# A change to a kernel

A Trainium2 kernel in raw Bass. Each change is traced through the code before it is run; then its result is given, and at the end why.

## The inputs

From the reference program:

~~~python
D_MODEL = 1024
BATCH = 1
SEQ = 1024
DEPTH = 2
DEC_BATCH = 8
DEC_SEQ = 8
PAST_LEN = 2048
PAGE_SIZE = 128
F32 = jnp.float32
N_EVEN = (DEPTH + 1) // 2
N_ODD = DEPTH // 2
GLA_HEADS = 4
GLA_DK = 64
GLA_DV = 128
GLA_GATE_RANK = 16
GLA_TAU = 16.0
GLA_CHUNK = 16
DSA_HEADS = 8
DSA_KV_HEADS = 2
DSA_GROUP = DSA_HEADS // DSA_KV_HEADS
HEAD_DIM = 64
IDX_HEADS = 8
IDX_DIM = 64
DSA_TOPK = 256
DSA_QBLOCK = 128
SWA_HEADS = 16
SWA_KV_HEADS = 4
SWA_GROUP = SWA_HEADS // SWA_KV_HEADS
WINDOW = 128
ROPE_THETA = 150000.0
D_FF = -(-8 * D_MODEL // (3 * 256)) * 256
ALPHA = (2.0 * DEPTH) ** 0.25
BETA = (8.0 * DEPTH) ** -0.25
LN_EPS = 1e-5
RMS_EPS = 1e-6
EVEN_COLS = (GLA_HEADS * GLA_DK, GLA_HEADS * GLA_DK, GLA_HEADS * GLA_DV, GLA_HEADS * GLA_DV, GLA_GATE_RANK,
             DSA_HEADS * HEAD_DIM, DSA_KV_HEADS * HEAD_DIM, DSA_KV_HEADS * HEAD_DIM,
             IDX_HEADS * IDX_DIM, IDX_DIM, IDX_HEADS)
EVEN_MIX = GLA_HEADS * GLA_DV + DSA_HEADS * HEAD_DIM
def setup_inputs(seed: int = 0) -> dict:
    key = jax.random.key(seed)
    ks = iter(jax.random.split(key, 32))
    nrm = lambda shape, scale: jax.random.normal(next(ks), shape, F32) * scale
    n_pages = PAST_LEN // PAGE_SIZE
    n_used = DEC_BATCH * n_pages
    n_pool = n_used + (n_used + 3) // 4
    perm = jax.random.permutation(next(ks), n_pool)
    page_table = perm[:n_used].reshape(DEC_BATCH, n_pages).astype(jnp.int32)
    return {
        "x_prompt": nrm((BATCH, SEQ, D_MODEL), 1.0),
        "x_sample": nrm((DEC_BATCH, DEC_SEQ, D_MODEL), 1.0),
        "cache_k": nrm((N_EVEN, n_pool, PAGE_SIZE, DSA_KV_HEADS, HEAD_DIM), 1.0),
        "cache_v": nrm((N_EVEN, n_pool, PAGE_SIZE, DSA_KV_HEADS, HEAD_DIM), 1.0),
        "cache_idx": nrm((N_EVEN, n_pool, PAGE_SIZE, IDX_DIM), 1.0),
        "state_gla": nrm((N_EVEN, DEC_BATCH, GLA_HEADS, GLA_DK, GLA_DV), 1.0),
        "state_swa_k": nrm((N_ODD, DEC_BATCH, WINDOW, SWA_KV_HEADS, HEAD_DIM), 1.0),
        "state_swa_v": nrm((N_ODD, DEC_BATCH, WINDOW, SWA_KV_HEADS, HEAD_DIM), 1.0),
        "page_table": page_table,
        "w_in_even": nrm((N_EVEN, D_MODEL, sum(EVEN_COLS)), D_MODEL ** -0.5),
        "gla_gate_w2": nrm((N_EVEN, GLA_GATE_RANK, GLA_HEADS * GLA_DK), GLA_GATE_RANK ** -0.5),
        "gla_gate_b": nrm((N_EVEN, GLA_HEADS * GLA_DK), 0.1),
        "gla_norm_g": 1.0 + nrm((N_EVEN, GLA_DV), 0.02),
        "w_out_even": nrm((N_EVEN, EVEN_MIX, D_MODEL), EVEN_MIX ** -0.5 * BETA),
        "w_in_odd": nrm((N_ODD, D_MODEL, sum(ODD_COLS)), D_MODEL ** -0.5),
        "swa_sinks": nrm((N_ODD, SWA_HEADS), 1.0),
        "w_out_odd": nrm((N_ODD, ODD_MIX, D_MODEL), ODD_MIX ** -0.5 * BETA),
        "ffn_w_gu": nrm((DEPTH, D_MODEL, 2 * D_FF), D_MODEL ** -0.5),
        "ffn_w_down": nrm((DEPTH, D_FF, D_MODEL), D_FF ** -0.5 * BETA),
        "ln_g": 1.0 + nrm((DEPTH, 2, D_MODEL), 0.02),
        "ln_b": nrm((DEPTH, 2, D_MODEL), 0.02),
    }
def setup_inputs(seed=0):
    import zlib
    import numpy as np
    out = dict(_drawn_inputs(seed))
    spreads = {}
    factors = {'gla_norm_g': 31.054,
     'swa_sinks': 8.0,
     'cache_k': 4.07,
     'cache_v': 3.288,
     'cache_idx': 3.466}
    for name, (base, spread) in spreads.items():
        noise = np.random.default_rng([zlib.crc32(name.encode()), seed]).standard_normal(out[name].shape)
        drawn = base * np.exp(spread * noise) if base else spread * noise
        out[name] = __import__('jax').numpy.asarray(drawn.astype(out[name].dtype))
    for name, factor in factors.items():
        out[name] = (out[name] * factor).astype(out[name].dtype)
    return out
~~~

## The kernel

This version passes the check below. Parts that the changes do not touch are left out, as marked.

~~~python
from contextlib import ExitStack
import math
import concourse.bass as bass
from concourse import mybir
ALU = mybir.AluOpType
ACT = mybir.ActivationFunctionType
AX_X = mybir.AxisListType.X
F32 = mybir.dt.float32
BF16 = mybir.dt.bfloat16
I32 = mybir.dt.int32
U8 = mybir.dt.uint8
P = 128
# ... lines 13 to 15 left out
NS = DEC_BATCH * DEC_SEQ
# ... lines 17 to 21 left out
GLA_H, DK, DV, TAU = 4, 64, 128, 16.0
HD = 64
W_GQ, W_GK, W_GV, W_GR, W_GG, W_DQ, W_DK, W_DV, W_IQ, W_IK, W_IW, W_END = (
    0, 256, 512, 1024, 1536, 1552, 2064, 2192, 2320, 2832, 2896, 2904)
C_GQ, C_GK, C_GV, C_GR, C_DQ, C_IQ, C_GG, C_DK, C_DV, C_IK, C_IW, C_END = (
# ... lines 27 to 33 left out
def by_group(start):
    return [((g * 2 + kv) * HD, start + (kv * 4 + g) * HD, HD) for g in range(4) for kv in range(2)]
# ... lines 36 to 38 left out
def in_projection(nc, st, x_tile, w, chunks, XT, dest, stores, tag, load_x):
# ... lines 40 to 44 left out
    with ExitStack() as ctx:
# ... lines 46 to 48 left out
        ps = ctx.enter_context(nc.psum_tensor(f"{tag}_ps", [P, 8, 512], F32))
# ... lines 50 to 56 left out
        with nc.Block() as block:
# ... lines 58 to 78 left out
            def _(pe):
                if load_x:
                    for i in range(TILES):
                        r = rows(i)
                        pe.wait_ge(x_in[i % 2], 16 * (i // 2 + 1))
                        for h in range(2):
# ... lines 85 to 87 left out
                            for k in range(4):
                                kk = 4 * h + k
                                last = nc.tensor.transpose(ps[:, j % 8, k * P:k * P + r],
                                                           xbuf[0:r, i % 2, kk * P:(kk + 1) * P], st.ident[0:r, 0:r])
# ... lines 92 to 143 left out
def gla(nc, st, A, C, O, H, Hs):
    NL = 8
    with ExitStack() as ctx:
# ... lines 147 to 164 left out
        ps = ctx.enter_context(nc.psum_tensor("gla_ps", [P, 8, 512], F32))
# ... lines 166 to 192 left out
        with nc.Block() as block:
# ... lines 194 to 214 left out
            def _(pe):
                def front_transposes(i):
# ... lines 217 to 221 left out
                    for p in range(2):
                        nc.tensor.transpose(tr[:, p * P:p * P + r], T[0:r, C_GQ + p * P:C_GQ + (p + 1) * P], st.ident[0:r, 0:r])
                        nc.tensor.transpose(tr[:, (2 + p) * P:(2 + p) * P + r], T[0:r, C_GK + p * P:C_GK + (p + 1) * P], st.ident[0:r, 0:r])
                    nc.tensor.transpose(gg_ps[0:16, 0:r], T[0:r, C_GG:C_GG + 16], st.ident[0:r, 0:r]).then_inc(t_done, 1)
# ... lines 226 to 248 left out
                for i in range(TILES):
# ... lines 250 to 253 left out
                    for p in range(2):
                        last = nc.tensor.transpose(misc[0:r, p * P:(p + 1) * P], kin[:, p, 0:r], st.ident[:, :])
# ... lines 256 to 274 left out
                    for h in range(GLA_H):
# ... lines 276 to 280 left out
                        else:
                            last = nc.tensor.matmul(o_of(h, r), oT[:, h % 2, h // 2, :], st.ident[:, :],
# ... lines 283 to 371 left out
            def _(dve):
# ... lines 373 to 437 left out
                def decay_state(i, state, b):
                    dec = decs[:, i % 2]
                    for h in range(GLA_H):
                        c0 = (h // 2) * 256 + (h % 2) * DV
                        ins = nc.vector.scalar_tensor_tensor(
                            out=state[half(h), h // 2, :], in0=state[half(h), h // 2, :],
                            scalar=dec[half(h), h // 2, b:b + 1], in1=misc[half(h), c0:c0 + DV],
# ... lines 445 to 495 left out
AS = HD ** -0.5
IWS = 512.0 ** -0.5
def dsa_prompt(nc, st, A, C, O, H, Hs, XT):
# ... lines 499 to 527 left out
    with ExitStack() as ctx:
# ... lines 529 to 532 left out
        rel = sb("rel", [P, 4, 512])
# ... lines 534 to 539 left out
        Pb, PT = sb("P", [P, 2, SEQ]), sb("PT", [P, 2, NT, P])
        mx, nm, sm, rs = sb("mx", [P, 2]), sb("nm", [P, 2]), sb("sm", [P, NH]), sb("rs", [P, NH])
        ps = ctx.enter_context(nc.psum_tensor("dsa_ps", [P, 8, 512], F32))
# ... lines 543 to 550 left out
        with nc.Block() as block:
# ... lines 552 to 556 left out
            def _(pe):
                def bank7(u):
# ... lines 559 to 561 left out
                    if u[0] == "iq":
                        for g in range(4):
                            last = nc.tensor.transpose(ps[:, 7, g * P:(g + 1) * P], T[:, C_IQ + g * P:C_IQ + (g + 1) * P], st.ident[:, :])
                    elif u[0] == "keys":
                        nc.tensor.transpose(ps[:, 7, 0:P], T[:, C_DK:C_DK + P], st.ident[:, :])
                        last = nc.tensor.transpose(ps[:, 7, P:2 * P], T[:, C_IK:C_IK + P], st.ident[:, :])
                    elif u[0] == "q":
                        for g in range(4):
                            last = nc.tensor.transpose(ps[:, 7, g * P:(g + 1) * P], T[:, C_DQ + g * P:C_DQ + (g + 1) * P], st.ident[:, :])
# ... lines 571 to 591 left out
                def transpose_probs(i, n):
                    a = i * NH + n
                    pe.wait_ge(e_done, a + 1)
                    for c in range(ptg(i)):
# ... lines 596 to 600 left out
                        for j in range(4 * c, min(4 * c + 4, i + 1)):
                            last = nc.tensor.transpose(ps[:, 4 + gn % 2, (j % 4) * P:(j % 4 + 1) * P],
                                                       Pb[:, a % 2, j * P:(j + 1) * P], st.ident[:, :])
                        last.then_inc(pt_done, 1)
                def values(i, n):
# ... lines 606 to 610 left out
                    for j in range(i + 1):
                        last = nc.tensor.matmul(ps[:, 6, h * HD:(h + 1) * HD], PT[:, a % 2, j, :],
                                                H[:, j, C_DV + kv * HD:C_DV + (kv + 1) * HD],
# ... lines 614 to 618 left out
                for i in range(NT):
# ... lines 620 to 629 left out
                    for k in range(KD):
                        c0 = C_GR + k * P if k < 4 else C_DQ + (k - 4) * P
                        last = nc.tensor.transpose(ps[:, 4 + k // 4, (k % 4) * P:(k % 4 + 1) * P],
                                                   T[:, c0:c0 + P], st.ident[:, :])
# ... lines 634 to 636 left out
            def _(act):
                def bank7(u):
# ... lines 639 to 647 left out
                    else:
# ... lines 649 to 651 left out
                        nc.scalar.activation(rel[:, d % 4, 0:n], ps[:, 7, 0:n], ACT.Relu).then_inc(p7_read, 1)
# ... lines 653 to 679 left out
            def _(dve):
                link = chained(dve, dch)
                dve.wait_ge(cin, 16)
                link(nc.vector.tensor_copy(identb[:, :], st.ident[:, :]))
# ... lines 684 to 686 left out
                def add_dots(u):
# ... lines 688 to 693 left out
                    if h == 0:
                        nc.vector.tensor_scalar(part, rel[:, d % 4, 0:n], iws[:, h:h + 1], None, ALU.mult).then_inc(dots_added, 1)
                    else:
                        dve.wait_ge(dots_added, d)
                        nc.vector.scalar_tensor_tensor(out=part, in0=rel[:, d % 4, 0:n], scalar=iws[:, h:h + 1], in1=part,
# ... lines 699 to 729 left out
                for i in range(NT):
# ... lines 731 to 748 left out
                    for kv in range(2):
                        ins = nc.vector.tensor_tensor(
                            T[:, C_DQ + kv * 256:C_DQ + (kv + 1) * 256].rearrange("p (g d) -> p g d", g=4),
                            ps[:, 6, kv * 256:(kv + 1) * 256].rearrange("p (g d) -> p g d", g=4),
                            rs[:, kv::2].unsqueeze(2).to_broadcast([P, 4, HD]), ALU.mult)
                    ins.then_inc(y_done, 1)
                dve.wait_ge(y_done, NT)
PAGES = 16
PAST = PAGES * P
LK = PAST + DEC_SEQ
CHUNKS = [(0, 512), (512, 512), (1024, 512), (1536, 512), (2048, 8)]
def dsa_sample(nc, st, A, C, O, Hs, XT):
    NB, NP_ = DEC_BATCH, DEC_BATCH // 2
# ... lines 762 to 764 left out
    with ExitStack() as ctx:
        sb = lambda n, s, d=F32: ctx.enter_context(nc.sbuf_tensor(f"smp_{n}", s, d))
        sem = lambda n: st.sem(f"smp_{n}")
        pages = sb("pages", [1, NB * PAGES], I32)
        idxp, ikT = sb("idxp", [P, 2, PAGES, HD]), sb("ikT", [HD, 2, LK])
        iqT, ikn = sb("iqT", [HD, NB, 8, DEC_SEQ]), sb("ikn", [HD, NS])
        rel = sb("rel", [NS, 2, 512])
        iwd = sb("iwd", [NS, NB])
        gat, gw = sb("gat", [NS, NB, NS]), sb("gw", [NS, NB, NS])
        sc, wk, m8 = sb("sc", [NS, LK]), sb("wk", [NS, LK]), sb("m8", [NS, 8])
        bias = sb("bias", [NS, LK], BF16)
        c8 = sb("c8", [NS, 8])
        spf, spb = sb("spf", [NS, NP_, P]), sb("spb", [NS, NP_, P], BF16)
        qz, KnT = sb("qz", [P, NB, 2, 4, DEC_SEQ]), sb("KnT", [P, NS])
        Kp, KT = sb("Kp", [P, 2, PAGES, P]), sb("KT", [P, 2, LK])
        Vp, Vn = sb("Vp", [P, 4, PAGES, P]), sb("Vn", [DEC_SEQ, NB, P])
        Pb, PT = sb("P", [P, LK]), sb("PT", [P, PAGES + 1, P])
        mx, nm, sm, rs = sb("mx", [P, 1]), sb("nm", [P, 1]), sb("sm", [P, 1]), sb("rs", [P, 1])
        yq = sb("yq", [P, NP_, HD])
        ps = ctx.enter_context(nc.psum_tensor("smp_ps", [P, 8, 512], F32))
        flat = ps[:, 0:5, :].rearrange("p b n -> p (b n)")
        cin, pin = sem("const_in"), sem("page_table_in")
        ix_in = [sem("index_pages0"), sem("index_pages1")]
        k_in, v_in = [sem("k_pages0"), sem("k_pages1")], [sem(f"v_pages{k}") for k in range(4)]
        w_out, w_in, vn_in = sem("iw_out"), sem("iw_in"), sem("v_new_in")
        h_t, h_c = sem("heads_transposed"), sem("heads_copied")
        it_done, it_copied = sem("index_transposed"), sem("index_copied")
        dt_done, dt_relu, sum_done = sem("dots"), sem("relu"), sem("summed")
        gw_done, b_done = sem("weights_ready"), sem("bias_ready")
        kt_done, kt_copied = sem("k_transposed"), sem("k_copied")
        s_done, m_done, e_done, pt_done, pt_copied = (sem("scores"), sem("max"), sem("probs"), sem("p_transposed"),
                                                      sem("p_copied"))
        o_done, y_done, y_out, y_in, yt_done, yt_copied = (sem("o"), sem("y"), sem("y_out"), sem("y_in"),
                                                           sem("yT"), sem("yT_copied"))
        dch, ach = sem("dve_step"), sem("act_step")
        zeroed = sem("qz_zeroed")
        def load_pages(eng, b, cache, dst, slot, landed):
            with eng.Fori(0, PAGES) as j:
                page = eng.value_load(pages[0:1, bass.ds(j + b * PAGES, 1)], min_val=0, max_val=n_pool - 1)
                src = cache[bass.ds(page, 1)]
                src = src.rearrange("o p k d -> (o p) (k d)") if len(src.shape) == 4 else src.rearrange("o p d -> (o p) d")
                eng.dma_start(dst[:, slot, bass.ds(j, 1), :].rearrange("p o c -> p (o c)"), src).then_inc(landed, 16)
        with nc.Block() as block:
            @block.sync
            def _(sp):
                sp.dma_start(pages[:, :], A["page_table"].rearrange("(o a) b -> o (a b)", o=1)).then_inc(pin, 16)
                sp.dma_start(scr_w, Hs[0:NS, C_IW:C_IW + 8]).then_inc(w_out, 16)
                for dst, src in ((gat[:, :, :], C["gather"]), (c8[:, :], C["causal8"]), (spf[:, :, :], C["spread"])):
                    sp.dma_start(dst, src).then_inc(cin, 16)
                sp.wait_ge(pin, 16)
                sp.wait_ge(w_out, 16)
                for h in range(8):
                    sp.dma_start(iwd[8 * h:8 * h + 8, :], bass.AP(scr_w.tensor, h, [[8, 8], [64, 8]]),
                                 allow_slow_non_contiguous=True).then_inc(w_in, 16)
                for b in range(NB):
                    sp.dma_start(Vn[:, b, :], Hs[8 * b:8 * b + 8, C_DV:C_DV + P]).then_inc(vn_in, 16)
                for b in range(NB):
                    if b >= 2:
                        sp.wait_ge(it_done, 4 * (b - 1))
                    load_pages(sp, b, A["cache_idx"][0], idxp, b % 2, ix_in[b % 2])
                for b in range(NB):
                    if b >= 2:
                        sp.wait_ge(kt_done, 4 * (b - 1))
                    load_pages(sp, b, A["cache_k"][0], Kp, b % 2, k_in[b % 2])
            @block.gpsimd
            def _(pool):
                pool.wait_ge(pin, 16)
                for b in range(4):
                    load_pages(pool, b, A["cache_v"][0], Vp, b % 4, v_in[b % 4])
                for p in range(NP_):
                    pool.wait_ge(y_done, p + 1)
                    for b2 in range(2):
                        pool.dma_start(bass.AP(scr_y.tensor, (2 * p + b2) * DEC_SEQ * 512, [[HD, 8], [512, DEC_SEQ], [1, HD]]),
                                       yq[64 * b2:64 * b2 + 64, p, :]).then_inc(y_out, 16)
                        if p + 2 < NP_:
                            load_pages(pool, 2 * p + 4 + b2, A["cache_v"][0], Vp, (2 * p + b2) % 4, v_in[(2 * p + b2) % 4])
                pool.wait_ge(y_out, 32 * NP_)
                pool.dma_start(Hs[0:NS, C_DQ:C_DQ + 512], scr_y).then_inc(y_in, 16)
                pool.wait_ge(y_in, 16)
            @block.tensor
            def _(pe):
                I64 = st.ident[0:NS, 0:NS]
                for h in range(8):
                    nc.tensor.transpose(ps[0:HD, 0, h * NS:(h + 1) * NS], Hs[0:NS, C_IQ + h * HD:C_IQ + (h + 1) * HD], I64)
                nc.tensor.transpose(ps[0:HD, 1, 0:NS], Hs[0:NS, C_IK:C_IK + HD], I64)
                nc.tensor.transpose(ps[:, 1, NS:2 * NS], Hs[0:NS, C_DK:C_DK + P], I64)
                for g in range(4):
# ... lines 852 to 884 stand in the diff
                    for q in range(4):
                        g = 4 * b + q
                        if g >= 2:
                            pe.wait_ge(kt_copied, g - 1)
                        for j in range(4):
                            last = nc.tensor.transpose(ps[:, 5 + g % 2, j * P:(j + 1) * P], Kp[:, s, 4 * q + j, :], st.ident[:, :])
                        last.then_inc(kt_done, 1)
                pe.wait_ge(dt_relu, 5 * NB)
                for p in range(NP_):
                    if p >= 1:
                        pe.wait_ge(pt_copied, 5 * p)
                    keys_T(2 * p)
                    keys_T(2 * p + 1)
                    pe.wait_ge(kt_copied, 8 * (p + 1))
                    if p == 0:
                        pe.wait_ge(b_done, 1)
                    else:
                        pe.wait_ge(e_done, p)
                    for c, (c0, n) in enumerate(CHUNKS):
                        nc.tensor.matmul(ps[:, c, 0:n], spb[:, p, :], bias[:, c0:c0 + n], start=True, stop=False)
                        for b2 in range(2):
                            last = nc.tensor.matmul(ps[64 * b2:64 * b2 + 64, c, 0:n],
                                                    qz[:, 2 * p + b2, :, :, :].rearrange("d v g q -> d (v g q)"),
                                                    KT[:, b2, c0:c0 + n], start=False, stop=True)
                    last.then_inc(s_done, 1)
                    pe.wait_ge(e_done, p + 1)
                    for c in range(5):
                        g = 5 * p + c
                        if g >= 2:
                            pe.wait_ge(pt_copied, g - 1)
                        for j in range(4 * c, min(4 * c + 4, PAGES + 1)):
                            n = P if j < PAGES else DEC_SEQ
                            last = nc.tensor.transpose(ps[0:n, 5 + g % 2, (j % 4) * P:(j % 4 + 1) * P],
                                                       Pb[:, j * P:j * P + n], st.ident[:, :])
                        last.then_inc(pt_done, 1)
                    pe.wait_ge(pt_copied, 5 * (p + 1))
                    pe.wait_ge(vn_in, 16 * NB)
                    if p >= 1:
                        pe.wait_ge(y_done, p)
                    for b2 in range(2):
                        vs = (2 * p + b2) % 4
                        pe.wait_ge(v_in[vs], 16 * PAGES * (p // 2 + 1))
                        r = slice(64 * b2, 64 * b2 + 64)
                        for j in range(PAGES):
                            nc.tensor.matmul(ps[r, 7, 0:P], PT[:, j, r], Vp[:, vs, j, :], start=(j == 0), stop=False)
                        last = nc.tensor.matmul(ps[r, 7, 0:P], PT[0:DEC_SEQ, PAGES, r], Vn[:, 2 * p + b2, :], start=False, stop=True)
                    last.then_inc(o_done, 1)
                pe.wait_ge(y_in, 16)
                for k in range(KD):
                    c0 = C_GR + k * P if k < 4 else C_DQ + (k - 4) * P
                    last = nc.tensor.transpose(ps[:, 0, k * NS:(k + 1) * NS], Hs[0:NS, c0:c0 + P], I64)
                last.then_inc(yt_done, 1)
            @block.scalar
            def _(act):
                act.wait_ge(h_t, 1)
                nc.scalar.copy(iqT[:, :, :, :].rearrange("d b h q -> d h b q"),
                               ps[0:HD, 0, :].rearrange("d (h b q) -> d h b q", h=8, b=NB)).then_inc(h_c, 1)
                nc.scalar.copy(ikn[:, :], ps[0:HD, 1, 0:NS]).then_inc(h_c, 1)
                nc.scalar.copy(KnT[:, :], ps[:, 1, NS:2 * NS]).then_inc(h_c, 1)
                act.wait_ge(zeroed, 1)
                for kv in range(2):
                    hf = slice(64 * kv, 64 * kv + 64)
                    nc.scalar.copy(qz[hf, :, kv, :, :].rearrange("d b g q -> d g b q"),
                                   ps[hf, 2, 0:4 * NS].rearrange("d (g b q) -> d g b q", g=4, b=NB)).then_inc(h_c, 1)
                act.wait_ge(h_c, 5)
                for b in range(NB):
                    s = b % 2
                    if b >= 2:
                        act.wait_ge(dt_done, 5 * (b - 1))
                    for q in range(4):
# ... lines 955 to 966 stand in the diff
                        if p >= 1 and b2 == 0:
                            act.wait_ge(s_done, p)
                        for q in range(4):
                            act.wait_ge(kt_done, 4 * b + q + 1)
                            ins = nc.scalar.copy(KT[:, b2, 512 * q:512 * (q + 1)], ps[:, 5 + (4 * b + q) % 2, :])
                            if q == 3:
                                link_kn = nc.scalar.copy(KT[:, b2, PAST:LK], KnT[:, 8 * b:8 * b + 8])
                                link_kn.then_inc(kt_copied, 1)
                            else:
                                ins.then_inc(kt_copied, 1)
                    act.wait_ge(m_done, p + 1)
                    if p >= 1:
                        act.wait_ge(pt_done, 5 * p)
                    nc.scalar.activation(Pb[:, :], flat[:, 0:LK], ACT.Exp, bias=nm[:, 0:1], scale=AS,
                                         accum_out=sm[:, 0:1]).then_inc(e_done, 1)
                act.wait_ge(yt_done, 1)
                nc.scalar.copy(XT[:, :, SEQ:NTOK], ps[:, 0, :].rearrange("p (k t) -> p k t", k=KD)).then_inc(yt_copied, 1)
                act.wait_ge(yt_copied, 1)
            @block.vector
            def _(dve):
                link = chained(dve, dch)
                nc.vector.memset(qz[:, :, :, :, :], 0.0).then_inc(zeroed, 1)
                dve.wait_ge(cin, 48)
                link(nc.vector.tensor_copy(spb[:, :, :], spf[:, :, :]))
                dve.wait_ge(w_in, 128)
                for b in range(NB):
                    link(nc.vector.tensor_scalar(gw[:, b, :], gat[:, b, :], iwd[:, b:b + 1], IWS, ALU.mult, ALU.mult))
                dve.sem_inc(gw_done, 1)
                dve.wait_ge(sum_done, 5 * NB)
                link(nc.vector.tensor_copy(sc[:, 0:PAST], ps[0:NS, 0:4, :].rearrange("p b n -> p (b n)")))
                link(nc.vector.tensor_tensor(sc[:, PAST:LK], ps[0:NS, 4, 0:8], c8[:, :], ALU.add))
                for k in range(TOPK // 8):
                    src = sc if k == 0 else wk
                    link(nc.vector.max(m8[:, :], src[:, :]))
                    link(nc.vector.match_replace(wk[:, :], m8[:, :], src[:, :], TAKEN))
                nc.vector.tensor_scalar(bias[:, :], wk[:, :], -2e38, NEG, ALU.is_ge, ALU.mult).then_inc(b_done, 1)
                for p in range(NP_):
                    dve.wait_ge(s_done, p + 1)
                    link(nc.vector.reduce_max(mx[:, :], flat[:, 0:LK], AX_X))
                    if p >= 1:
                        dve.wait_ge(e_done, p)
                    nc.vector.tensor_scalar(nm[:, :], mx[:, :], -AS, None, ALU.mult).then_inc(m_done, 1)
                    if p >= 1:
                        dve.wait_ge(o_done, p)
                    for c in range(5):
                        g = 5 * p + c
                        dve.wait_ge(pt_done, g + 1)
                        if c < 4:
                            nc.vector.tensor_copy(PT[:, 4 * c:4 * c + 4, :],
                                                  ps[:, 5 + g % 2, :].rearrange("p (a t) -> p a t", a=4)).then_inc(pt_copied, 1)
                        else:
                            nc.vector.tensor_copy(PT[0:DEC_SEQ, PAGES, :], ps[0:DEC_SEQ, 5 + g % 2, 0:P]).then_inc(pt_copied, 1)
                    dve.wait_ge(e_done, p + 1)
                    link(nc.vector.reciprocal(rs[:, :], sm[:, :]))
                    dve.wait_ge(o_done, p + 1)
                    for b2 in range(2):
                        for kv in range(2):
                            r = slice(64 * b2 + 32 * kv, 64 * b2 + 32 * kv + 32)
                            ins = nc.vector.tensor_scalar(yq[r, p, :], ps[r, 7, kv * HD:(kv + 1) * HD], rs[r, 0:1],
                                                          None, ALU.mult)
                    ins.then_inc(y_done, 1)
class LayerNorm:
    def __init__(self, st, ctx, tag, l, which, X, A):
        nc = st.nc
        self.nc, self.X = nc, X
        self.src = [bcast_rows(A["ln_g"][l, which], D), bcast_rows(A["ln_b"][l, which], D)]
        sb = lambda n, s: ctx.enter_context(nc.sbuf_tensor(f"{tag}_{n}", s, F32))
        self.gb, self.stats, self.mv, self.rstd = (sb("gb", [P, 2, D]), sb("stats", [P, 2, 12]), sb("mv", [P, 2, 2]),
                                                   sb("rstd", [P, 2, 1]))
        self.gb_in, self.var_ready, self.std_ready, self.scaled, self.gained, self.norm_done = (
            st.sem(f"{tag}_{n}") for n in ("gb_in", "var_ready", "std_ready", "scaled", "gained", "norm_done"))
    def load(self, eng):
        for k in range(2):
            eng.dma_start(self.gb[:, k, :], self.src[k]).then_inc(self.gb_in, 16)
    def dve_stats(self, i, link):
        r, v, s = rows(i), self.nc.vector, i % 2
        for h in range(2):
            link(v.bn_stats(self.stats[0:r, s, 6 * h:6 * h + 6], self.X[0:r, i, 512 * h:512 * h + 512]))
        link(v.bn_aggr(self.mv[0:r, s, :], self.stats[0:r, s, :]))
        v.tensor_scalar(self.mv[0:r, s, 1:2], self.mv[0:r, s, 1:2], LN_EPS, None, ALU.add).then_inc(self.var_ready, 1)
    def act(self, act, i):
        r, s = rows(i), i % 2
        act.wait_ge(self.var_ready, i + 1)
        if i >= 2:
            act.wait_ge(self.scaled, i - 1)
        self.nc.scalar.activation(self.rstd[0:r, s, :], self.mv[0:r, s, 1:2], ACT.Sqrt).then_inc(self.std_ready, 1)
    def dve_scale(self, dve, i, link):
        r, s = rows(i), i % 2
        dve.wait_ge(self.std_ready, i + 1)
        link(self.nc.vector.reciprocal(self.rstd[0:r, s, :], self.rstd[0:r, s, :]))
        self.nc.vector.tensor_scalar(self.X[0:r, i, :], self.X[0:r, i, :], self.mv[0:r, s, 0:1], self.rstd[0:r, s, :],
                                     ALU.subtract, ALU.mult).then_inc(self.scaled, 1)
    def pool(self, pool, i):
        r = rows(i)
        if i == 0:
            pool.wait_ge(self.gb_in, 32)
        pool.wait_ge(self.scaled, i + 1)
        self.nc.gpsimd.tensor_tensor(self.X[0:r, i, :], self.X[0:r, i, :], self.gb[0:r, 0, :], ALU.mult).then_inc(self.gained, 1)
        pool.wait_ge(self.gained, i + 1)
        self.nc.gpsimd.tensor_tensor(self.X[0:r, i, :], self.X[0:r, i, :], self.gb[0:r, 1, :], ALU.add).then_inc(self.norm_done, 1)
def out_projection(nc, st, A, w, l, XT, X, x_rows):
    tag = f"out{l}"
    with ExitStack() as ctx:
        sem = lambda n: st.sem(f"{tag}_{n}")
        wbuf = ctx.enter_context(nc.sbuf_tensor(f"{tag}_w", [P, 2, KD, 512], F32))
        ps = ctx.enter_context(nc.psum_tensor(f"{tag}_ps", [P, 8, 512], F32))
        ln = LayerNorm(st, ctx, f"{tag}_ln", l, 0, X, A)
        w_in, x_in = [sem("w_in0"), sem("w_in1")], sem("x_in")
        mm_done, added, t_done, t_copied, dch = sem("mm_done"), sem("added"), sem("transposed"), sem("copied"), sem("dve_step")
        w_v = w.rearrange("(k p) n -> p k n", p=P)
        with nc.Block() as block:
# ... lines 1078 to 1083 left out
            def _(pe):
                def transposes(i):
                    pe.wait_ge(ln.norm_done, i + 1)
                    for h in range(2):
# ... lines 1088 to 1090 left out
                        for k in range(4):
                            kk = 4 * h + k
                            last = nc.tensor.transpose(ps[:, 4 + j % 4, k * P:k * P + r], X[0:r, i, kk * P:(kk + 1) * P],
                                                       st.ident[0:r, 0:r])
# ... lines 1095 to 1159 left out
def ffn_up(nc, st, w, tag, XT, aT):
    w_v = w.rearrange("(k p) n -> p k n", p=P)
    with ExitStack() as ctx:
# ... lines 1163 to 1165 left out
        ps = ctx.enter_context(nc.psum_tensor(f"{tag}_ps", [P, 3, 2, 512], F32))
        w_in = [sem("w_in0"), sem("w_in1")]
        mm_done, silu_done, prod_done = sem("mm_done"), sem("silu_done"), sem("prod_done")
        with nc.Block() as block:
# ... lines 1170 to 1181 left out
            def _(pe):
                def body(it, first):
                    for s in range(2):
                        pe.wait_ge(w_in[s], it * 32 + 32)
                        for t, (t0, n) in enumerate(TOKC):
# ... lines 1187 to 1197 left out
            def _(act):
                def body(it, first):
                    for s in range(2):
                        for t, (t0, n) in enumerate(TOKC):
# ... lines 1202 to 1209 left out
            def _(dve):
                with dve.Fori(0, KF // 2) as it:
                    for s in range(2):
                        for t, (t0, n) in enumerate(TOKC):
# ... lines 1214 to 1217 left out
def ffn_down(nc, st, A, l, tag, aT, XT, X, y_out):
    NCH, KH = D // NF, KF // 2
    w_v = A["ffn_w_down"][l].rearrange("(k p) n -> p k n", p=P)
    with ExitStack() as ctx:
        sem = lambda n: st.sem(f"{tag}_{n}")
        wbuf = ctx.enter_context(nc.sbuf_tensor(f"{tag}_w", [P, KF, NF], F32))
        ps = ctx.enter_context(nc.psum_tensor(f"{tag}_ps", [P, 8, 512], F32))
# ... lines 1225 to 1232 left out
        with nc.Block() as block:
# ... lines 1234 to 1250 left out
            def _(pe):
# ... lines 1252 to 1271 left out
                def transposes(i):
                    pe.wait_ge(ln.norm_done, i + 1)
                    for h in range(2):
# ... lines 1275 to 1277 left out
                        for k in range(4):
                            kk = 4 * h + k
                            last = nc.tensor.transpose(ps[:, 6 + j % 2, k * P:k * P + r], X[0:r, i, kk * P:(kk + 1) * P],
                                                       st.ident[0:r, 0:r])
# ... lines 1282 to 1340 left out
def swa_prompt(nc, st, A, C, O, H, XT):
    units = [(m, v) for m in range(2) for v in range(2)]
    NU = len(units)
    with ExitStack() as ctx:
# ... lines 1345 to 1353 left out
        Pb, PT = sb("P", [P, 2, 4, 2 * P]), sb("PT", [P, 2, 8, P])
        ps = ctx.enter_context(nc.psum_tensor("swa_ps", [P, 8, 512], F32))
# ... lines 1356 to 1361 left out
        with nc.Block() as block:
# ... lines 1363 to 1387 left out
            def _(pe):
                pe.wait_ge(const_ready, 1)
                for i in range(NT):
                    T = H[:, i, :]
                    w, k0 = (P, P) if i == 0 else (2 * P, 0)
                    c0 = max(i - 1, 0) * P
# ... lines 1394 to 1396 left out
                    for j in range(8):
                        nc.tensor.transpose(ps[:, 4 + j // 4, (j % 4) * P:(j % 4 + 1) * P], T[:, SQ + j * P:SQ + (j + 1) * P],
                                            st.ident[:, :])
                    if i >= 1:
                        pe.wait_ge(y_done, i)
                    for m in range(2):
                        last = nc.tensor.transpose(ps[:, 6, m * P:(m + 1) * P], T[:, SK + m * P:SK + (m + 1) * P], st.ident[:, :])
                    last.then_inc(t_done, 1)
                    pe.wait_ge(t_copied, 3 * (i + 1))
                    def scores(u):
# ... lines 1407 to 1410 left out
                        for b in range(2):
# ... lines 1412 to 1415 left out
                            for g2 in range(2):
                                last = nc.tensor.matmul(o2[:, g2 * w:(g2 + 1) * w], qT[hf, 4 * m + 2 * b + g2, :],
                                                        KT[hf, m, c0:c0 + w], start=False, stop=True, skip_group_check=True)
                        last.then_inc(s_done, 1)
                    def attend(u):
# ... lines 1421 to 1427 left out
                        for g in range(4):
                            for b in range(nb):
                                last = nc.tensor.transpose(ps[:, 4 + g // 2, ((g % 2) * nb + b) * P:((g % 2) * nb + b + 1) * P],
                                                           Pb[:, a % 2, g, b * P:(b + 1) * P], st.ident[:, :])
# ... lines 1432 to 1434 left out
                        for g in range(4):
                            h = (2 * m + v) * 4 + g
                            for b in range(nb):
                                last = nc.tensor.matmul(ps[:, 6 + m, (h % 8) * HD:(h % 8 + 1) * HD], PT[:, a % 2, g * nb + b, :],
                                                        H[:, c0 // P + b, SV + (2 * m + v) * HD:SV + (2 * m + v + 1) * HD],
# ... lines 1440 to 1447 left out
                    for k in range(KD):
                        last = nc.tensor.transpose(ps[:, 4 + k // 4, (k % 4) * P:(k % 4 + 1) * P], T[:, k * P:(k + 1) * P],
                                                   st.ident[:, :])
# ... lines 1451 to 1491 left out
            def _(dve):
                link = chained(dve, dch)
                dve.wait_ge(cin, 64)
                link(nc.vector.tensor_copy(identb[:, :], st.ident[:, :]))
# ... lines 1496 to 1506 left out
                for i in range(NT):
# ... lines 1508 to 1546 left out
                    for m in range(2):
                        ins = nc.vector.tensor_tensor(
                            H[:, i, SQ + 512 * m:SQ + 512 * m + 512].rearrange("p (h d) -> p h d", d=HD),
                            ps[:, 6 + m, :].rearrange("p (h d) -> p h d", d=HD),
                            rs[:, 8 * m:8 * m + 8].unsqueeze(2).to_broadcast([P, 8, HD]), ALU.mult)
# ... lines 1552 to 1554 left out
def swa_sample(nc, st, A, C, O, H, XT):
    NB, NK = DEC_BATCH, P + DEC_SEQ
    scr = nc.dram_tensor("scratch_ys", (NS, D), F32, kind="Internal").ap()
    T = H[:, NT, :]
    with ExitStack() as ctx:
# ... lines 1560 to 1567 left out
        Pb, PT = sb("P", [P, NB, NK]), sb("PT", [P, NB, P])
        PTn = sb("PTn", [DEC_SEQ, NB, P])
        yq, Y = sb("yq", [P, NB, HD]), sb("Y", [NS, D])
        ps = ctx.enter_context(nc.psum_tensor("sws_ps", [P, 8, 512], F32))
# ... lines 1572 to 1578 left out
        with nc.Block() as block:
            @block.sync
            def _(sp):
# ... lines 1582 to 1594 left out
                for b in range(NB):
                    sp.dma_start(bass.AP(scr.tensor, b * DEC_SEQ * D, [[HD, 16], [D, DEC_SEQ], [1, HD]]), yq[:, b, :]).then_inc(y_out, 16)
# ... lines 1597 to 1600 left out
            def _(pe):
                I64 = st.ident[0:NS, 0:NS]
# ... lines 1603 to 1608 left out
                for b in range(0, NB, 2):
# ... lines 1610 to 1612 left out
                    for j in range(4):
                        last = nc.tensor.transpose(ps[:, 6 + g % 2, j * P:(j + 1) * P],
                                                   Kb[:, b + j // 2, (j % 2) * P:(j % 2 + 1) * P], st.ident[:, :])
# ... lines 1616 to 1627 left out
                for b in range(NB):
                    nc.tensor.transpose(ps[:, 3 + b // 4, (b % 4) * P:(b % 4 + 1) * P], Pb[:, b, 0:P], st.ident[:, :])
                for b in range(NB):
                    last = nc.tensor.transpose(ps[0:DEC_SEQ, 6 + b // 4, (b % 4) * P:(b % 4 + 1) * P], Pb[:, b, P:NK], st.ident[:, :])
# ... lines 1632 to 1678 left out
            def _(dve):
                link = chained(dve, dch)
                link(nc.vector.memset(qz[:, :, :, :, :, :], 0.0))
                link(nc.vector.tensor_copy(identb[:, :], st.ident[:, :]))
# ... lines 1683 to 1698 left out
                for kv in range(4):
                    r, v = slice(32 * kv, 32 * kv + 32), kv % 2
                    ins = nc.vector.tensor_tensor(
                        yq[r, :, :], ps[r, 0:2, :].rearrange("p c (b d) -> p (c b) d", b=4)[:, :, v * HD:(v + 1) * HD],
                        rs[r, :].unsqueeze(2).to_broadcast([32, NB, HD]), ALU.mult)
# ... lines 1704 to 1738 left out
def build(nc, A, C, O):
    with ExitStack() as ctx:
        st = State(nc, ctx)
        st.ident = st.sbuf("ident", [P, P])
        s_c = st.sem("const_in")
        with nc.Block() as block:
            @block.sync
            def _(sp):
                sp.dma_start(st.ident[:, :], C["ident"]).then_inc(s_c, 16)
# ... lines 1748 to 1753 left out
        with ExitStack() as mix:
            Hs = mix.enter_context(nc.sbuf_tensor("Hs", [P, C_END], F32))
            with ExitStack() as mixp:
                H = mixp.enter_context(nc.sbuf_tensor("H", [P, NT, C_END], F32))
                stores = []
                for out_p, out_s, a, b in ((O[2], O[8], C_DK, C_DV), (O[3], O[9], C_DV, C_IK), (O[4], O[10], C_IK, C_IK + HD)):
# ... lines 1760 to 1799 left out
def shape_constants():
    import numpy as np
    c = {"ident": np.eye(128, dtype=np.float32)}
# ... lines 1803 to 1835 left out
def kernel(**inputs):
# ... lines 1837 to 1850 left out
    for i, shape in enumerate(_OUTS):
# ... lines 1852 to 1855 left out
~~~

## The check

Each version is built for the chip and then run in the instruction-level simulator with its race detector on. The run must end, and the outputs must be finite and agree with the reference within bounds. A version can fail by a data race, a semaphore race, a deadlock, NaN or inf, wrong values, a read of memory that it has not written, or a refusal by the build. The simulator fills memory that was never written with NaN and refuses most reads of bytes that still belong to an earlier tile. The race detector takes semaphore waits and drains, with what follows from them, as order. Queue order serves between TensorE's matmuls and transposes, except in the row-tile case below; on another engine it does not order a compute instruction's write after an earlier compute instruction's read, whatever the distance. It also counts as data races, when nothing orders them, two engines on one PSUM bank and 32-partition quadrant, reads included; two matmuls from different row tiles of one tiling mode into one bank and quadrant; and two Pool instructions in which different Q7 cores both read or both write the same 16 partitions, the cores being counted from each operand's start partition. A wait on an engine's compute instruction covers its earlier compute instructions. Most reads of SBUF or PSUM bytes last written under another tensor's name are refused, padding included.

## Change 1, to the kernel above

~~~diff
--- before.py
+++ after.py
@@ -852,33 +852,38 @@
                     last = nc.tensor.transpose(ps[:, 2, g * NS:(g + 1) * NS], Hs[0:NS, C_DQ + g * P:C_DQ + (g + 1) * P], I64)
                 last.then_inc(h_t, 1)
                 pe.wait_ge(h_c, 5)
+                def index_keys_T(b, q):
+                    s, g = b % 2, 4 * b + q
+                    if q == 0:
+                        pe.wait_ge(ix_in[s], 16 * PAGES * (b // 2 + 1))
+                    if g >= 1:
+                        pe.wait_ge(it_copied, g + (g - 1) // 4)
+                    for j in range(4):
+                        last = nc.tensor.transpose(ps[0:HD, 5, j * P:(j + 1) * P], idxp[:, s, 4 * q + j, :], st.ident[:, :])
+                    last.then_inc(it_done, 1)
+                def add_heads(b, c):
+                    g, n = 5 * b + c, CHUNKS[c][1]
+                    pe.wait_ge(dt_relu, g + 1)
+                    if g == 0:
+                        pe.wait_ge(gw_done, 1)
+                    nc.tensor.matmul(ps[0:NS, c, 0:n], gw[:, b, :], rel[:, g % 2, 0:n],
+                                     start=(b == 0), stop=(b == NB - 1)).then_inc(sum_done, 1)
+                for q in range(4):
+                    index_keys_T(0, q)
                 for b in range(NB):
                     s = b % 2
-                    pe.wait_ge(ix_in[s], 16 * PAGES * (b // 2 + 1))
-                    for q in range(4):
-                        g = 4 * b + q
-                        if g >= 1:
-                            pe.wait_ge(it_copied, g + (g - 1) // 4)
-                        for j in range(4):
-                            last = nc.tensor.transpose(ps[0:HD, 5, j * P:(j + 1) * P], idxp[:, s, 4 * q + j, :], st.ident[:, :])
-                        last.then_inc(it_done, 1)
                     pe.wait_ge(it_copied, 5 * (b + 1))
-                    def add_heads(c):
-                        g, (c0, n) = 5 * b + c, CHUNKS[c]
-                        pe.wait_ge(dt_relu, g + 1)
-                        if g == 0:
-                            pe.wait_ge(gw_done, 1)
-                        nc.tensor.matmul(ps[0:NS, c, 0:n], gw[:, b, :], rel[:, g % 2, 0:n],
-                                         start=(b == 0), stop=(b == NB - 1)).then_inc(sum_done, 1)
                     for c, (c0, n) in enumerate(CHUNKS):
                         g = 5 * b + c
                         if g >= 2:
                             pe.wait_ge(dt_relu, g - 1)
                         nc.tensor.matmul(ps[0:NS, 6 + g % 2, 0:n], iqT[:, b, :, :].rearrange("d h q -> d (h q)"),
                                          ikT[:, s, c0:c0 + n], start=True, stop=True).then_inc(dt_done, 1)
-                        if c >= 1:
-                            add_heads(c - 1)
-                    add_heads(4)
+                        if c < 4 and b + 1 < NB:
+                            index_keys_T(b + 1, c)
+                        if g >= 1:
+                            add_heads((g - 1) // 5, (g - 1) % 5)
+                add_heads(NB - 1, 4)
                 def keys_T(b):
                     s = b % 2
                     pe.wait_ge(k_in[s], 16 * PAGES * (b // 2 + 1))
@@ -955,12 +960,6 @@
                         act.wait_ge(it_done, 4 * b + q + 1)
                         nc.scalar.copy(ikT[:, s, 512 * q:512 * (q + 1)], ps[0:HD, 5, :]).then_inc(it_copied, 1)
                     nc.scalar.copy(ikT[:, s, PAST:LK], ikn[:, 8 * b:8 * b + 8]).then_inc(it_copied, 1)
-                    for c, (c0, n) in enumerate(CHUNKS):
-                        g = 5 * b + c
-                        act.wait_ge(dt_done, g + 1)
-                        if g >= 2:
-                            act.wait_ge(sum_done, g - 1)
-                        nc.scalar.activation(rel[:, g % 2, 0:n], ps[0:NS, 6 + g % 2, 0:n], ACT.Relu).then_inc(dt_relu, 1)
                 for p in range(NP_):
                     for b2 in range(2):
                         b = 2 * p + b2
~~~

### Trace

1. The diff, in order.
   - Hunk 1a defines `index_keys_T(b, q)`. It touches `ix_in`, `it_copied`, PSUM bank 5, `idxp` and `it_done`.
   - Hunk 1b defines `add_heads(b, c)`. It touches `dt_relu`, `gw_done`, `gw`, `rel`, PSUM banks 0 to 4 and `sum_done`.
   - Hunk 1c runs `index_keys_T(0, q)` four times before the loop and drops the transposes at the head of each `b`.
   - Hunk 1d issues the next sequence's transposes between dot products, delays `add_heads` by one chunk across `b`, and adds `add_heads(NB - 1, 4)` after the loop.
   - Hunk 2, in the scalar stream, deletes the five-chunk loop holding `act.wait_ge(dt_done, g + 1)`, `act.wait_ge(sum_done, g - 1)` and the `ACT.Relu` that writes `rel` and increments `dt_relu`. It adds nothing.

2. Hunk 1a, the counts. For `b = 0` the g values are 0 to 3. The waits are `ix_in[0] >= 256`, then `it_copied >= 1`, `>= 2`, `>= 3`. The scalar stream increments `it_copied` after each copy of bank 5 and once more for `ikn`, so it reaches 5 per sequence. For g = 4 the wait is `4 + 3 // 4 = 4`, which is the fourth copy of bank 5, the last reader of that bank for sequence 0. For g = 5 the wait is `5 + 4 // 4 = 6`, the first copy of sequence 1. For the last, g = 31, it is `31 + 30 // 4 = 38`: seven sequences give 35, and three copies of sequence 7 make 38. Bank 5 is therefore always read before it is rewritten.

3. The `idxp` slots. Does an early transpose read a slot before its pages land? `index_keys_T(1, 0)` waits `ix_in[1] >= 256`, which is 16 pages times 16. Slot 0 is reloaded for `b = 2` only after `sp.wait_ge(it_done, 4)`, and the value 4 means the four transposes groups of sequence 0 finished. This closes, with the full count awaited as the Trainium skill's DMA page requires.

4. The `ikT` slots. Sequence 1 copies go to slot 1 while the dots of sequence 0 read slot 0. For `b = 2` the scalar stream first waits `dt_done >= 5`, so all five dots of sequence 0 are over. The dots of sequence `b` wait `it_copied >= 5 * (b + 1)`, which includes the `ikn` copy. That order holds.

5. Banks. Dots write bank `6 + g % 2`, transposes bank 5, sums banks 0 to 4 on rows 0 to 63. The scalar copies read bank 5 while dots write banks 6 and 7. No shared bank arises between the two engines, given the waits in step 2.

6. Hunk 1b and the removed block. Who increments `dt_relu` in the new version? In the version before, the only printed increment is the deleted line `nc.scalar.activation(rel[:, g % 2, 0:n], ps[0:NS, 6 + g % 2, 0:n], ACT.Relu).then_inc(dt_relu, 1)`. The sync stream raises `pin`, `w_out`, `cin`, `w_in`, `vn_in`, `ix_in` and `k_in`. The Pool stream raises `v_in`, `y_out` and `y_in`. The vector stream raises `zeroed`, its step semaphore, `gw_done`, `b_done`, `m_done`, `pt_copied` and `y_done`. The remaining scalar stream raises `h_c`, `it_copied`, `kt_copied`, `e_done` and `yt_copied`. The tensor stream only waits on `dt_relu`. The whole of this function's scalar block is printed, together with the diff, and holds no moved copy of the loop. Nothing writes `rel` either.

7. Could `add_heads` pass without that increment? Run the tensor stream:
   - After the four transposes and `it_copied >= 5`, `b = 0`, `c = 0`: g = 0, no wait on `dt_relu`; the dot goes to bank 6 and `dt_done` becomes 1. `index_keys_T(1, 0)` waits `it_copied >= 4`, satisfied, and `it_done` becomes 5. `g >= 1` is false.
   - `c = 1`: g = 1, no wait for the dot; bank 7, `dt_done` becomes 2. `index_keys_T(1, 1)` waits `it_copied >= 6`; the scalar stream, now at `b = 1`, sees `it_done >= 5`, copies and reaches 6. `it_done` becomes 6.
   - Then `add_heads(0, 0)` executes `pe.wait_ge(dt_relu, 1)` with `dt_relu` at 0. It stays there.

8. The other streams at that point. The scalar stream, after the second copy of sequence 1, waits `it_done >= 7`, which needs the stalled tensor queue. Sync has loaded sequence 2 and waits `it_done >= 8` for sequence 3. The vector stream finishes `gw` and waits `sum_done >= 40`, with `sum_done` at 0. Pool issues four value loads and waits `y_done >= 1`. Every stream is stopped on a semaphore only another stopped stream could raise, and `dt_relu` has no raiser at all. The stall follows on every schedule.

9. Does something fail before the stall? The missing producer of `rel` would otherwise show as a read of unwritten memory in the `add_heads` matmul, but that matmul sits behind the wait that never passes. A NaN therefore cannot arise from it. The later waits `dt_relu >= 40` before `keys_T` are unreachable too.

10. Legality of the moved operands. The transposes still put `idxp[:, s, 4 * q + j, :]`, 128 by 64, into 64 partitions of bank 5, and the sums keep their start and stop flags by `b`. Nothing new in shape or memory asks for a refusal, and no tensor grows.

11. Weighing. The rearranged tensor order balances in every count examined. The one fault is that the Relu loop vanished from the scalar stream, leaving `dt_relu` without any increment. It is certain and is met at the second chunk of the first sequence, before any race or unwritten read can be reached. The forecast is a hang with the tensor queue on `dt_relu >= 1`.

Verdict before the run: it deadlocks (chance of passing: 2 in 100).

### Result

The version deadlocked.

~~~text
DeadlockException: Deadlock detected!
simulate(): machine quiescent with 20 timeline(s) still parked — deadlock:
  core 0 I-6461: parked on SemWait { wait: SyncWait { sync_type: semaphore, id: 115, ant_name: Some("smp_index_transposed"), wait_mode: sem_ge_imm, wait_value: Some(8), wait_reg: None }, receive_overhead_ns: 0 }
  core 0 I-7051: parked on SemWait { wait: SyncWait { sync_type: semaphore, id: 130, ant_name: Some("smp_y"), wait_mode: sem_ge_imm, wait_value: Some(1), wait_reg: None }, receive_overhead_ns: 8 }
  core 0 I-7255: parked on SemWait { wait: SyncWait { sync_type: semaphore, id: 118, ant_name: Some("smp_relu"), wait_mode: sem_ge_imm, wait_value: Some(1), wait_reg: None }, receive_overhead_ns: 12 }
  core 0 I-8070: parked on SemWait { wait: SyncWait { sync_type: semaphore, id: 115, ant_name: Some("smp_index_transposed"), wait_mode: sem_ge_imm, wait_value: Some(7), wait_reg: None }, receive_overhead_ns: 8 }
  core 0 I-8248: parked on SemWait { wait: SyncWait { sync_type: semaphore, id: 119, ant_name: Some("smp_summed"), wait_mode: sem_ge_imm, wait_value: Some(40), wait_reg: None }, receive_overhead_ns: 7 }
[cut]
~~~

## Trying a fix

Step 6 found this fault: `smp_relu` is `dt_relu`, and the tensor wait for 1 has no raiser once the Relu loop is gone. The scalar wait for 7 and the sync wait for 8 on `smp_index_transposed`, and the vector wait for 40 on `smp_summed`, follow from it.

~~~diff
--- before.py
+++ after.py
@@ -953,12 +953,23 @@
                                    ps[hf, 2, 0:4 * NS].rearrange("d (g b q) -> d g b q", g=4, b=NB)).then_inc(h_c, 1)
                 act.wait_ge(h_c, 5)
+                def copy_index_keys(b, q):
+                    s = b % 2
+                    if q == 0 and b >= 2:
+                        act.wait_ge(dt_done, 5 * (b - 1))
+                    act.wait_ge(it_done, 4 * b + q + 1)
+                    nc.scalar.copy(ikT[:, s, 512 * q:512 * (q + 1)], ps[0:HD, 5, :]).then_inc(it_copied, 1)
+                    if q == 3:
+                        nc.scalar.copy(ikT[:, s, PAST:LK], ikn[:, 8 * b:8 * b + 8]).then_inc(it_copied, 1)
+                for q in range(4):
+                    copy_index_keys(0, q)
                 for b in range(NB):
-                    s = b % 2
-                    if b >= 2:
-                        act.wait_ge(dt_done, 5 * (b - 1))
-                    for q in range(4):
-                        act.wait_ge(it_done, 4 * b + q + 1)
-                        nc.scalar.copy(ikT[:, s, 512 * q:512 * (q + 1)], ps[0:HD, 5, :]).then_inc(it_copied, 1)
-                    nc.scalar.copy(ikT[:, s, PAST:LK], ikn[:, 8 * b:8 * b + 8]).then_inc(it_copied, 1)
+                    for c, (c0, n) in enumerate(CHUNKS):
+                        g = 5 * b + c
+                        act.wait_ge(dt_done, g + 1)
+                        if g >= 2:
+                            act.wait_ge(sum_done, g - 1)
+                        nc.scalar.activation(rel[:, g % 2, 0:n], ps[0:NS, 6 + g % 2, 0:n], ACT.Relu).then_inc(dt_relu, 1)
+                        if c < 4 and b + 1 < NB:
+                            copy_index_keys(b + 1, c)
                 for p in range(NP_):
                     for b2 in range(2):
~~~

Each Relu again fills `rel` and raises `dt_relu`, 40 in all. The old loop as it stood would stall: its Relu 2 waits `dt_done >= 3` while the tensor queue waits `it_copied >= 6`. Copying chunk `c` of sequence `b + 1` after each Relu matches the tensor order. Relu g needs only sum g - 2, issued before dot g. The `ikT`, `rel` and bank counts stay as they were; the remaining risk is an overlooked ordering. Chance of passing: 94 in 100.

The patched version passed the check.

The pass confirms that the waits on `dt_relu` are now met, with no race reported; the patched version was not run on a chip. The patch cures the fault and keeps the change's tensor order. Copy `c` of sequence `b + 1` queues behind Relu `c` of sequence `b`, on which it does not depend; in the kernel before the change, it queued behind all five Relus of sequence `b`. "Relu g needs only sum g - 2" is false: it also waits `dt_done >= g + 1`.

## Why change 1 failed

The deciding rule comes from the code: a wait needs a reachable increment. Before the change, the scalar stream's Relu loop supplied one for each chunk, and the same instruction filled `rel` before the sum read it. Because `dt_relu` had no other source, no order of the tensor stream could meet the wait. A chip would hang too (not run); the Trainium skill's page on debugging hangs lists unsatisfiable semaphore waits as a cause.

The trace in hindsight. The forecast was right. Step 6 decided it, by listing the increments of every stream and finding none for `dt_relu`; step 7 placed the stall. The failing run stopped before any matmul read the unwritten `rel`, as step 9 held. The patched version keeps the tensor order, which agrees with the counts closed in steps 2 to 5. What step 11 left unsaid is that this order balances only if the scalar stream can copy sequence `b + 1` between the Relus of sequence `b`.

To carry over. When a change removes a loop from one engine's stream, list each semaphore that loop raised and each buffer it wrote, and find the remaining or moved producer before judging any reordering beside it. If the loop is restored, check its place against the new order of the other streams.
